# A change to a kernel

A Trainium2 kernel in Tile. Each change is traced through the code before it is run; then its result is given, and at the end why.

## The inputs

From the reference program:

~~~python
D_MODEL = 1024
BATCH = 1
SEQ = 512
DEPTH = 1
MIX_WIDTH = D_MODEL
ATTN_WIDTH = MIX_WIDTH // 2
LRU_WIDTH = MIX_WIDTH - ATTN_WIDTH
DIFF_HEAD_DIM = 64
DIFF_V_DIM = 2 * DIFF_HEAD_DIM
N_DIFF_HEADS = ATTN_WIDTH // DIFF_V_DIM
ROPE_DIM = DIFF_HEAD_DIM // 4
ROPE_THETA = 500000.0
Q_BLOCK = 128
LRU_BLOCKS = 8
LRU_BLOCK_WIDTH = LRU_WIDTH // LRU_BLOCKS
CONV_WIDTH = 4
CONV_PAD = (2, 1)
LRU_C = 8.0
N_DIRS = 2
N_KEYS = 128
N_EXPERTS = N_KEYS * N_KEYS
PEER_HEADS = 8
PEER_TOPK = 16
DIM_KEY = 128
HALF_KEY = DIM_KEY // 2
PEER_BLOCK = 128
PLE_DIM = 256
POS_OFFSET_MAX = 1024
EPS = 1e-6
Q_COLS = N_DIFF_HEADS * 2 * DIFF_HEAD_DIM
K_COLS = N_DIFF_HEADS * 2 * DIFF_HEAD_DIM
V_COLS = N_DIFF_HEADS * DIFF_V_DIM
IN_COLS = Q_COLS + K_COLS + V_COLS + 2 * LRU_WIDTH
kernel_name = "hybrid_diffattn_rglru_peer_encoder"
~~~

The reference program's inputs, by name, type and shape:

~~~text
x: float32 [1, 512, 1024]
p: float32 [1, 1, 512, 256]
positions: int32 [1, 512]
norm_mix_g: float32 [1, 1024]
w_in: float32 [1, 1024, 2560]
lambda_q1: float32 [1, 64]
lambda_k1: float32 [1, 64]
lambda_q2: float32 [1, 64]
lambda_k2: float32 [1, 64]
diff_norm_g: float32 [1, 128]
conv_w: float32 [1, 4, 512]
conv_b: float32 [1, 512]
lru_wa: float32 [1, 2, 8, 64, 64]
lru_ba: float32 [1, 2, 512]
lru_wx: float32 [1, 2, 8, 64, 64]
lru_bx: float32 [1, 2, 512]
lru_lambda: float32 [1, 2, 512]
lru_norm_g: float32 [1, 512]
w_out: float32 [1, 1024, 1024]
norm_ffn_g: float32 [1, 1024]
peer_wq: float32 [1, 1024, 1024]
peer_keys1: float32 [1, 128, 64]
peer_keys2: float32 [1, 128, 64]
peer_u: float32 [1, 16384, 1024]
peer_v: float32 [1, 16384, 1024]
norm_ple_g: float32 [1, 1024]
ple_w_gate: float32 [1, 1024, 1024]
ple_w_proj: float32 [1, 256, 1024]
final_norm_g: float32 [1024]
~~~

## The kernel

This version passes the check below.

~~~python
import math
from contextlib import ExitStack
import numpy as np
import concourse.bass as bass
import concourse.tile as tile
from concourse import mybir
from concourse.masks import make_identity
from concourse._compat import with_exitstack
F32 = mybir.dt.float32
R = mybir.dt.float32r
BF = mybir.dt.bfloat16
I32 = mybir.dt.int32
U32 = mybir.dt.uint32
AF = mybir.ActivationFunctionType
ALU = mybir.AluOpType
AX = mybir.AxisListType
PSUM = bass.MemoryType.PSUM
P = 128
D = 1024
DK = D // P
T = 512
NT = T // P
EPS = 1e-6
HEADS = 8
K = 16
ROPE_THETA = 500000.0
LAMBDA_INIT = 0.8 - 0.6 * math.exp(-0.3 * 0)
NEG = -3.0e38
ND_U, ND_V = 3, 3
TB = 16
GBUFS = 4
BG_U, BG_V, SIDE = 3.4, 1.8, 0.3
C_MIX, C_FFN, C_PLE, C_CW, C_CB, C_BA, C_BX, C_LAM, C_LNG, C_DNG = 0, 8, 16, 24, 40, 44, 52, 60, 68, 72
N_VEC = 73
ROW_LEN = [K // (a + 1) for a in range(K)]
ROW_START = [sum(ROW_LEN[:a]) for a in range(K)]
NCAND = sum(ROW_LEN)
@with_exitstack
def trunk(ctx, tc, x, xT, pT, pos, w_lru, w_qkv, w_out, w_q, keys, wab, w_gate, w_proj,
          vec, row, ut, u, v, out, dbg=None):
    nc = tc.nc
    const = ctx.enter_context(tc.tile_pool(name="const", bufs=1))
    ident = const.tile([P, P], F32, name="ident")
    make_identity(nc, ident)
    ones = const.tile([P, P], F32, name="ones")
    nc.gpsimd.memset(ones, 1.0)
    vc = const.tile([P, N_VEC], F32, name="vc")
    nc.sync.dma_start(vc, vec)
    dng = const.tile([P, 1], F32, name="dng")
    nc.vector.tensor_scalar(dng, vc[:, C_DNG:C_DNG + 1], 1.0 - LAMBDA_INIT, None, op0=ALU.mult)
    h = const.tile([P, NT, D], F32, name="h")
    rstd = const.tile([P, 4, NT], F32, name="rstd")
    def col(c):
        return vc[:, c:c + 1]
    def split(src, hi, lo, scale=None):
        nc.scalar.activation(hi, src, AF.Copy, scale=1.0 if scale is None else scale)
        if scale is None:
            nc.vector.tensor_sub(lo, src, hi.bitcast(F32))
        else:
            nc.vector.scalar_tensor_tensor(lo, src, scale, hi.bitcast(F32), op0=ALU.mult, op1=ALU.subtract)
    def mm3(ps, lh, ll, rh, rl, first, last):
        nc.tensor.matmul(ps, lhsT=lh, rhs=rh, start=first, stop=False)
        nc.tensor.matmul(ps, lhsT=lh, rhs=rl, start=False, stop=False)
        nc.tensor.matmul(ps, lhsT=ll, rhs=rh, start=False, stop=last)
    def rsqrt_mean(dst, ss, n):
        nc.vector.tensor_scalar(dst, ss, 1.0 / n, EPS, op0=ALU.mult, op1=ALU.add)
        nc.scalar.activation(dst, dst, AF.Sqrt)
        nc.vector.reciprocal(dst, dst)
    def bcast_rows(pool, ps, cols):
        for i, c in enumerate(cols):
            dg = pool.tile([P, P], F32, tag="diag", name="dg", bufs=2)
            nc.vector.tensor_scalar(dg, ident, c, None, op0=ALU.mult)
            nc.tensor.matmul(ps[:, i * P:(i + 1) * P], lhsT=ones, rhs=dg, start=True, stop=True)
    with ExitStack() as st:
        res = st.enter_context(tc.tile_pool(name="res", bufs=1))
        wk = st.enter_context(tc.tile_pool(name="wk", bufs=2))
        mm = st.enter_context(tc.tile_pool(name="mm", bufs=4, space=PSUM))
        tr = st.enter_context(tc.tile_pool(name="tr", bufs=2, space=PSUM))
        rc = st.enter_context(tc.tile_pool(name="rc", bufs=2, space=PSUM))
        qk = res.tile([P, NT, D], F32, name="qk")
        vh = res.tile([P, NT, T], R, name="vh")
        vl = res.tile([P, NT, T], R, name="vl")
        sq8 = res.tile([P, 64], F32, name="sq8")
        s1 = ExitStack()
        ga = s1.enter_context(tc.tile_pool(name="ga", bufs=1))
        uc = ga.tile([P, 4, T], F32, name="uc")
        gz = ga.tile([P, 4, T], F32, name="gz")
        gates = ga.tile([P, 16, T], F32, name="gates")
        av = ga.tile([P, 8, T], F32, name="av")
        sx = ExitStack()
        ra = sx.enter_context(tc.tile_pool(name="ra", bufs=1, side="right"))
        wr = sx.enter_context(tc.tile_pool(name="wr", bufs=2, side="right"))
        xgh = ra.tile([P, DK, T], R, name="xgh")
        xgl = ra.tile([P, DK, T], R, name="xgl")
        def lru_w(ct):
            w = wr.tile([P, DK, P], F32, tag="w", name="w", bufs=3)
            nc.sync.dma_start(w, w_lru[ct])
            wh = wr.tile([P, DK, P], R, tag="wh", name="wh")
            wl = wr.tile([P, DK, P], R, tag="wl", name="wl")
            split(w, wh, wl)
            return wh, wl
        xrs = []
        for k2 in range(4):
            xr = wr.tile([P, 2, T], F32, tag="w", name="xr", bufs=3)
            nc.sync.dma_start(xr, xT[2 * k2 * P:2 * (k2 + 1) * P, :].rearrange("(k p) t -> p k t", p=P))
            for kk in range(2):
                k = 2 * k2 + kk
                split(xr[:, kk, :], xgh[:, k, :], xgl[:, k, :], scale=col(C_MIX + k))
            if k2 == 0:
                wnext = lru_w(0)
        for t in range(NT):
            nc.scalar.dma_start(h[:, t, :], x[t * P:(t + 1) * P, :])
            nc.scalar.activation(gates[:, 12:14, :].rearrange("p a b -> p (a b)"), h[:, t, :], AF.Square,
                                 accum_out=rstd[:, 3, t:t + 1])
        rsqrt_mean(rstd[:, 0, :], rstd[:, 3, :], D)
        rb = ra.tile([P, T], F32, name="rb")
        sp = res.tile([P, 8], F32, name="sp")
        spz = res.tile([P, 8], F32, name="spz")
        spw = res.tile([P, 8], F32, name="spw")
        ncl = res.tile([P, 2, 8], F32, name="ncl")
        lam = res.tile([P, 4], F32, name="lam")
        sin = res.tile([P, NT, 8], F32, name="sin")
        cos = res.tile([P, NT, 8], F32, name="cos")
        def rates():
            lam8 = vc[:, C_LAM:C_LAM + 8]
            nc.vector.scalar_tensor_tensor(sp, lam8, -1.0, lam8, op0=ALU.mult, op1=ALU.min)
            nc.scalar.activation(spz, sp, AF.Exp)
            nc.vector.tensor_scalar(spw, spz, 2.0, None, op0=ALU.add)
            nc.vector.reciprocal(spw, spw)
            nc.vector.tensor_mul(spz, spz, spw)
            nc.vector.tensor_mul(spw, spz, spz)
            nc.vector.memset(sp, 1.0 / 21.0)
            for n in range(19, -1, -2):
                nc.vector.tensor_mul(sp, sp, spw)
                nc.vector.tensor_scalar(sp, sp, 1.0 / n, None, op0=ALU.add)
            nc.vector.tensor_mul(sp, sp, spz)
            nc.vector.tensor_scalar(spz, lam8, -1.0, 0.0, op0=ALU.mult, op1=ALU.max)
            nc.vector.scalar_tensor_tensor(sp, sp, 2.0, spz, op0=ALU.mult, op1=ALU.add)
            nc.vector.tensor_scalar(ncl[:, 0, :], sp, -8.0, None, op0=ALU.mult)
            nc.vector.tensor_scalar(ncl[:, 1, :], sp, 8.0, None, op0=ALU.mult)
            lamv = wk.tile([P, 4, 64], F32, name="lamv", bufs=1)
            nc.sync.dma_start(lamv, row[:, 0:256].to_broadcast([P, 256]).rearrange("p (a b) -> p a b", a=4))
            for m in range(2):
                nc.vector.tensor_mul(lamv[:, 2 * m, :], lamv[:, 2 * m, :], lamv[:, 2 * m + 1, :])
                nc.vector.reduce_sum(lam[:, m:m + 1], lamv[:, 2 * m, :], axis=AX.X)
            nc.scalar.activation(lam[:, 0:2], lam[:, 0:2], AF.Exp)
            nc.vector.tensor_sub(lam[:, 2:3], lam[:, 1:2], lam[:, 0:1])
            nc.vector.tensor_scalar(lam[:, 2:3], lam[:, 2:3], LAMBDA_INIT, None, op0=ALU.subtract)
        def rotary():
            posi = wk.tile([P, NT], I32, name="posi", bufs=1)
            nc.sync.dma_start(posi, pos)
            posf = wk.tile([P, NT], F32, name="posf", bufs=1)
            nc.vector.tensor_copy(posf, posi)
            invf = wk.tile([P, 8], F32, name="invf", bufs=1)
            for i in range(8):
                nc.gpsimd.memset(invf[:, i:i + 1], float(np.float32(ROPE_THETA ** (-2.0 * i / 16.0))))
            ang = wk.tile([P, NT, 8], F32, name="ang", bufs=1)
            nc.vector.tensor_tensor(ang, posf[:, :, None].to_broadcast([P, NT, 8]),
                                    invf[:, None, :].to_broadcast([P, NT, 8]), op=ALU.mult)
            rnd = wk.tile([P, NT, 8], F32, name="rnd", bufs=1)
            magic = 12582912.0
            nc.vector.tensor_scalar(rnd, ang, 1.0 / (2.0 * math.pi), magic, op0=ALU.mult, op1=ALU.add)
            nc.vector.tensor_scalar(rnd, rnd, magic, None, op0=ALU.subtract)
            tp = 2.0 * math.pi
            c1 = math.floor(tp * 2 ** 8) / 2 ** 8
            c2 = math.floor((tp - c1) * 2 ** 20) / 2 ** 20
            c3 = tp - c1 - c2
            for c in (c1, c2, c3):
                nc.vector.scalar_tensor_tensor(ang, rnd, -c, ang, op0=ALU.mult, op1=ALU.add)
            lim = 3.1415925
            nc.vector.tensor_scalar(ang, ang, lim, -lim, op0=ALU.min, op1=ALU.max)
            nc.scalar.activation(sin, ang, AF.Sin)
            nc.vector.scalar_tensor_tensor(ang, ang, -1.0, ang, op0=ALU.mult, op1=ALU.min)
            nc.vector.tensor_scalar(ang, ang, math.pi / 2, None, op0=ALU.add)
            nc.scalar.activation(cos, ang, AF.Sin)
        for ct in range(8):
            wh, wl = wnext
            if ct < 7:
                wnext = lru_w(ct + 1)
            ps = mm.tile([P, T], F32, tag="mm", name="ps")
            for k in range(DK):
                mm3(ps, wh[:, k, :], wl[:, k, :], xgh[:, k, :], xgl[:, k, :], k == 0, k == DK - 1)
            if ct == 0:
                psr = tr.tile([P, T], F32, tag="tr", name="psr")
                bcast_rows(wk, psr, [rstd[:, 0, t:t + 1] for t in range(NT)])
                nc.scalar.copy(rb, psr)
            if ct < 4:
                wa = wr.tile([P, 4, P], F32, tag="wa", name="wa")
                nc.sync.dma_start(wa, wab[ct])
                wah = wr.tile([P, 4, P], R, tag="wah", name="wah")
                wal = wr.tile([P, 4, P], R, tag="wal", name="wal")
                split(wa, wah, wal)
                up = wr.tile([P, T + 4], F32, tag="up", name="up", bufs=1)
                nc.gpsimd.memset(up, 0.0)
                nc.vector.tensor_mul(up[:, 2:T + 2], ps, rb)
                nc.scalar.activation(uc[:, ct, :], up[:, 0:T], AF.Identity,
                                     scale=col(C_CW + ct), bias=col(C_CB + ct))
                for k in range(1, 4):
                    nc.vector.scalar_tensor_tensor(uc[:, ct, :], up[:, k:k + T], col(C_CW + 4 * k + ct),
                                                   uc[:, ct, :], op0=ALU.mult, op1=ALU.add)
                uh = wr.tile([P, T], R, tag="uh", name="uh", bufs=1)
                ul = wr.tile([P, T], R, tag="ul", name="ul", bufs=1)
                split(uc[:, ct, :], uh, ul)
                for da in range(4):
                    i = da * 4 + ct
                    psg = rc.tile([P, T], F32, tag="rc", name="psg")
                    mm3(psg, wah[:, da, :], wal[:, da, :], uh, ul, True, True)
                    bias = (C_BA, C_BX)[da % 2] + (da // 2) * 4 + ct
                    nc.scalar.activation(gates[:, i, :], psg, AF.Sigmoid, bias=col(bias))
            else:
                nc.vector.tensor_mul(gz[:, ct - 4, :], ps, rb)
                if ct == 5:
                    rates()
                if ct == 6:
                    rotary()
        late_mix = []
        def recurrence():
            for ct in range(4):
                nc.scalar.activation(gz[:, ct, :], gz[:, ct, :], AF.Gelu_apprx_tanh)
            yield
            for dc in range(8):
                i = (dc // 4) * 8 + dc % 4
                nc.scalar.activation(av[:, dc, :], gates[:, i, :], AF.Exp, scale=ncl[:, 0, dc:dc + 1])
                nc.scalar.activation(gates[:, i, :], gates[:, i, :], AF.Tanh, scale=ncl[:, 1, dc:dc + 1])
                tmp = wk.tile([P, T], F32, tag="tmp", name="tmp")
                nc.vector.tensor_mul(tmp, av[:, dc, :], av[:, dc, :])
                nc.vector.scalar_tensor_tensor(gates[:, i, :], tmp, 1.0, gates[:, i, :], op0=ALU.add, op1=ALU.mult)
                nc.vector.tensor_mul(gates[:, i + 4, :], gates[:, i + 4, :], uc[:, dc % 4, :])
                yield
            for dc in range(8):
                i = (dc // 4) * 8 + dc % 4
                nc.scalar.activation(gates[:, i, :], gates[:, i, :], AF.Sqrt)
                nc.vector.tensor_mul(gates[:, i, :], gates[:, i, :], gates[:, i + 4, :])
                a_, b_, o_ = av[:, dc, :], gates[:, i, :], gates[:, i + 4, :]
                if dc >= 4:
                    a_, b_, o_ = a_[:, ::-1], b_[:, ::-1], o_[:, ::-1]
                nc.vector.tensor_tensor_scan(o_, a_, b_, 0.0, op0=ALU.mult, op1=ALU.add)
                yield
            for ct in range(4):
                nc.vector.tensor_add(gates[:, ct, :], gates[:, 4 + ct, :], gates[:, 12 + ct, :])
                nc.vector.tensor_mul(gates[:, ct, :], gates[:, ct, :], gz[:, ct, :])
                nc.scalar.activation(gz[:, ct, :], gates[:, ct, :], AF.Square)
                yield
        rg = recurrence()
        for blk in range(3):
            accs = []
            for t in range(NT):
                pst = mm.tile([P, T], F32, tag="mm", name="pst")
                accs.append(pst)
            for k2 in range(4):
                w2 = wr.tile([P, 2, T], F32, tag="w", name="w2", bufs=3)
                nc.sync.dma_start(w2, w_qkv[blk, :, 2 * k2:2 * k2 + 2, :])
                wh2 = wr.tile([P, 2, T], R, tag="wh", name="wh2")
                wl2 = wr.tile([P, 2, T], R, tag="wl", name="wl2")
                split(w2, wh2, wl2)
                for kk in range(2):
                    k = 2 * k2 + kk
                    for t in range(NT):
                        mm3(accs[t], xgh[:, k, t * P:(t + 1) * P], xgl[:, k, t * P:(t + 1) * P],
                            wh2[:, kk, :], wl2[:, kk, :], k == 0, k == DK - 1)
                for _ in range(2):
                    next(rg, None)
            for t in range(NT):
                rs = rstd[:, 0, t:t + 1]
                if blk < 2:
                    nc.scalar.activation(qk[:, t, blk * T:(blk + 1) * T], accs[t], AF.Copy, scale=rs)
                else:
                    split(accs[t], vh[:, t, :], vl[:, t, :], scale=rs)
                if blk == 1:
                    g = qk[:, t, :].rearrange("p (g d) -> p g d", d=64)
                    x1, x2 = g[:, :, 0:8], g[:, :, 8:16]
                    cb = cos[:, t, None, :].to_broadcast([P, 16, 8])
                    sb = sin[:, t, None, :].to_broadcast([P, 16, 8])
                    rt = wk.tile([P, 4, 16, 8], F32, tag="tmp", name="rt")
                    nc.vector.tensor_mul(rt[:, 0], x1, cb)
                    nc.vector.tensor_mul(rt[:, 1], x2, sb)
                    nc.vector.tensor_mul(rt[:, 2], x2, cb)
                    nc.vector.tensor_mul(rt[:, 3], x1, sb)
                    nc.vector.tensor_sub(x1, rt[:, 0], rt[:, 1])
                    nc.vector.tensor_add(x2, rt[:, 2], rt[:, 3])
        for _ in rg:
            pass
        sx.close()
        mx = st.enter_context(tc.tile_pool(name="mx", bufs=1, side="right", reuse_waits="tile"))
        mixh = mx.tile([P, DK, T], R, name="mixh")
        mixl = mx.tile([P, DK, T], R, name="mixl")
        for ct in range(4):
            split(gates[:, ct, :], mixh[:, 4 + ct, :], mixl[:, 4 + ct, :], scale=col(C_LNG + ct))
        psq = tr.tile([P, T], F32, tag="tr", name="psq")
        for t in range(NT):
            for ct in range(4):
                nc.tensor.matmul(psq[:, 2 * t:2 * t + 2], lhsT=gz[:, ct, t * P:(t + 1) * P], rhs=ones[:, 0:2],
                                 start=ct == 0, stop=ct == 3)
        nc.vector.tensor_copy(sq8[:, 0:8], psq[:, 0:8])
        rsqrt_mean(rstd[:, 1, :], sq8[:, 0:8].rearrange("p (t two) -> p t two", two=2)[:, :, 0], 512)
        s1.close()
        at = st.enter_context(tc.tile_pool(name="at", bufs=1, reuse_waits="tile"))
        aw = st.enter_context(tc.tile_pool(name="aw", bufs=2, reuse_waits="tile"))
        wo = st.enter_context(tc.tile_pool(name="wo", bufs=1, side="right", reuse_waits="tile"))
        def wo_load(half):
            woh = wo.tile([P, 4, D], R, tag="woh", name="woh")
            wol = wo.tile([P, 4, D], R, tag="wol", name="wol")
            for k in range(4):
                w = wo.tile([P, D], F32, tag="w", name="w", bufs=2)
                nc.sync.dma_start(w, w_out[(half * 4 + k) * P:(half * 4 + k + 1) * P, :])
                split(w, woh[:, k, :], wol[:, k, :])
                yield
            yield woh, wol
        def rec_out():
            for x_ in wo_load(1):
                yield
            woh, wol = x_
            for t in range(NT):
                tt = slice(t * P, (t + 1) * P)
                for n in range(2):
                    ns = slice(n * T, (n + 1) * T)
                    psb = rc.tile([P, T], F32, tag="rc", name="psb")
                    for k in range(4):
                        mm3(psb, mixh[:, 4 + k, tt], mixl[:, 4 + k, tt], woh[:, k, ns], wol[:, k, ns], k == 0, k == 3)
                    nc.vector.scalar_tensor_tensor(h[:, t, ns], psb, rstd[:, 1, t:t + 1], h[:, t, ns],
                                                   op0=ALU.mult, op1=ALU.add)
                    yield
        ro = rec_out()
        oT = at.tile([P, 4, T], F32, name="oT")
        rd = at.tile([P, 16], F32, name="rd")
        osq = at.tile([P, 4, T], F32, name="osq")
        for hd in range(4):
            qkh = aw.tile([P, 2, T], R, tag="qkh", name="qkh")
            qkl = aw.tile([P, 2, T], R, tag="qkl", name="qkl")
            for s in range(2):
                pt = tr.tile([P, T], F32, tag="tr", name="pt")
                g = s * 4 + hd
                for t in range(NT):
                    nc.tensor.transpose(pt[:, t * P:(t + 1) * P], qk[:, t, g * P:(g + 1) * P], ident)
                split(pt, qkh[:, s, :], qkl[:, s, :])
            wTh = aw.tile([P, NT, T], R, tag="wTh", name="wTh", bufs=1)
            wTl = aw.tile([P, NT, T], R, tag="wTl", name="wTl", bufs=1)
            for qt in range(NT):
                sm = aw.tile([P, 8], F32, tag="sm", name="sm", bufs=4)
                pe = aw.tile([P, 2, T], F32, tag="pe", name="pe", bufs=3)
                for m in range(2):
                    r0, r1 = m * 64, m * 64 + 64
                    pss = mm.tile([P, T], F32, tag="mm", name="pss")
                    qs = slice(qt * P, (qt + 1) * P)
                    mm3(pss, qkh[r0:r1, 0, qs], qkl[r0:r1, 0, qs], qkh[r0:r1, 1, :], qkl[r0:r1, 1, :], True, True)
                    nc.vector.reduce_max(sm[:, m:m + 1], pss, axis=AX.X)
                    nc.vector.tensor_scalar(sm[:, 2 + m:3 + m], sm[:, m:m + 1], -0.125, None, op0=ALU.mult)
                    nc.scalar.activation(pe[:, m, :], pss, AF.Exp, scale=0.125, bias=sm[:, 2 + m:3 + m],
                                         accum_out=sm[:, 4 + m:5 + m])
                nc.vector.reciprocal(sm[:, 6:8], sm[:, 4:6])
                nc.vector.tensor_mul(sm[:, 7:8], sm[:, 7:8], lam[:, 2:3])
                nc.scalar.activation(pe[:, 1, :], pe[:, 1, :], AF.Copy, scale=sm[:, 7:8])
                nc.vector.scalar_tensor_tensor(pe[:, 0, :], pe[:, 0, :], sm[:, 6:7], pe[:, 1, :],
                                               op0=ALU.mult, op1=ALU.add)
                pw = tr.tile([P, NT, P], F32, tag="tr", name="pw")
                for kt in range(NT):
                    nc.tensor.transpose(pw[:, kt, :], pe[:, 0, kt * P:(kt + 1) * P], ident)
                split(pw, wTh[:, :, qt * P:(qt + 1) * P], wTl[:, :, qt * P:(qt + 1) * P])
                next(ro, None)
            pso = mm.tile([P, T], F32, tag="mm", name="pso")
            hs = slice(hd * P, (hd + 1) * P)
            for kt in range(NT):
                mm3(pso, vh[:, kt, hs], vl[:, kt, hs], wTh[:, kt, :], wTl[:, kt, :], kt == 0, kt == NT - 1)
            nc.scalar.activation(oT[:, hd, :], pso, AF.Copy, scale=1.0)
            nc.scalar.activation(osq[:, hd, :], pso, AF.Square)
        for _ in ro:
            pass
        for x_ in wo_load(0):
            pass
        woh, wol = x_
        pq = tr.tile([P, T], F32, tag="tr", name="pq")
        for i in range(16):
            nc.tensor.matmul(pq[:, 2 * i:2 * i + 2], lhsT=osq[:, i // 4, (i % 4) * P:(i % 4 + 1) * P],
                             rhs=ones[:, 0:2], start=True, stop=True)
        nc.vector.tensor_copy(sq8[:, 0:32], pq[:, 0:32])
        rsqrt_mean(rd, sq8[:, 0:32].rearrange("p (t two) -> p t two", two=2)[:, :, 0], P)
        for hd in range(4):
            pb = tr.tile([P, T], F32, tag="tr", name="pb")
            bcast_rows(wk, pb, [rd[:, 4 * hd + t:4 * hd + t + 1] for t in range(NT)])
            nc.scalar.activation(oT[:, hd, :], oT[:, hd, :], AF.Copy, scale=dng)
            nc.vector.tensor_mul(oT[:, hd, :], oT[:, hd, :], pb)
            split(oT[:, hd, :], mixh[:, hd, :], mixl[:, hd, :])
        for t in range(NT):
            tt = slice(t * P, (t + 1) * P)
            for n in range(2):
                ns = slice(n * T, (n + 1) * T)
                psa = mm.tile([P, T], F32, tag="mm", name="psa")
                for k in range(4):
                    mm3(psa, mixh[:, k, tt], mixl[:, k, tt], woh[:, k, ns], wol[:, k, ns], k == 0, k == 3)
                nc.vector.tensor_add(h[:, t, ns], h[:, t, ns], psa)
    if dbg is not None and "h1" in dbg:
        for t in range(NT):
            nc.sync.dma_start(dbg["h1"][t * P:(t + 1) * P, :], h[:, t, :])
        if "stop" in dbg:
            return
    peer = ctx.enter_context(tc.tile_pool(name="peer", bufs=1))
    dram = ctx.enter_context(tc.tile_pool(name="dram", bufs=1, space=bass.MemoryType.DRAM))
    NU, NV = ND_U * P, ND_V * P
    NTB = NV // TB
    gd = dram.tile([NTB, P, P * TB], F32, name="gd")
    ld = dram.tile([P, P, NU], F32, name="ld")
    x2g = peer.tile([P, NT - ND_U, D], F32, name="x2g")
    qidx = peer.tile([P, NT - ND_U, P], I32, name="qidx")
    qidxv = peer.tile([P, NT - ND_V, P], I32, name="qidxv")
    qg = peer.tile([P, NT, P], F32, name="qg")
    gx = ctx.enter_context(ExitStack())
    gp = gx.enter_context(tc.tile_pool(name="gp", bufs=GBUFS))
    pss = ctx.enter_context(ExitStack())
    psu = pss.enter_context(tc.tile_pool(name="psu", bufs=2, space=PSUM))
    ux = ExitStack()
    xp = ux.enter_context(tc.tile_pool(name="xp", bufs=1))
    x2h = xp.tile([P, DK, T], R, name="x2h")
    x2l = xp.tile([P, DK, T], R, name="x2l")
    up = ux.enter_context(tc.tile_pool(name="up", bufs=2, reuse_waits="tile"))
    def u_load(j):
        ur = up.tile([P, DK, P], F32, tag="ur", name="ur", bufs=3)
        nc.sync.dma_start(ur, ut[j])
        return ur
    def u_split(ur):
        uh = up.tile([P, DK, P], R, tag="uh", name="uh")
        ul = up.tile([P, DK, P], R, tag="ul", name="ul")
        split(ur, uh, ul)
        return uh, ul
    def u_mm(uhl):
        uh, ul = uhl
        psl = psu.tile([P, NU], F32, tag="psl", name="psl")
        for k in range(DK):
            mm3(psl, uh[:, k, :], ul[:, k, :], x2h[:, k, 0:NU], x2l[:, k, 0:NU], k == 0, k == DK - 1)
        lg = up.tile([P, NU], F32, tag="lg", name="lg", bufs=3)
        nc.scalar.activation(lg, psl, AF.Gelu_apprx_tanh)
        return lg
    e0 = ExitStack()
    bp = e0.enter_context(tc.tile_pool(name="bp", bufs=1, side="right"))
    iota = bp.tile([P, P], F32, name="iota")
    nc.gpsimd.iota(iota, pattern=[[1, P]], base=0, channel_multiplier=0, allow_small_or_imprecise_dtypes=True)
    iob = bp.tile([P, K], BF, name="iob")
    nc.vector.tensor_copy(iob, iota[:, 0:K])
    starts = bp.tile([P, K], BF, name="starts")
    dstart = bp.tile([P, K], BF, name="dstart")
    for a in range(K):
        nc.gpsimd.memset(starts[:, a:a + 1], float(ROW_START[a]))
        nc.gpsimd.memset(dstart[:, a:a + 1], float(ROW_START[a] - (ROW_START[a - 1] if a else 0)))
    qh = bp.tile([P, HEADS, T], R, name="qh")
    ql = bp.tile([P, HEADS, T], R, name="ql")
    kh = bp.tile([P, 2 * P], R, name="kh")
    kl = bp.tile([P, 2 * P], R, name="kl")
    psb = e0.enter_context(tc.tile_pool(name="psb", bufs=2, space=PSUM))
    with ExitStack() as st:
        nw = st.enter_context(tc.tile_pool(name="nw", bufs=2, side="right"))
        frow = nw.tile([P, D], F32, name="frow", bufs=1)
        nc.sync.dma_start(frow, row[:, 256:256 + D].to_broadcast([P, D]))
        x2 = nw.tile([P, NT, D], F32, name="x2", bufs=1)
        for t in range(NT):
            jk = nw.tile([P, D], F32, tag="junk", name="jk", bufs=1)
            nc.scalar.activation(jk, h[:, t, :], AF.Square, accum_out=rstd[:, 3, t:t + 1])
            rsqrt_mean(rstd[:, 2, t:t + 1], rstd[:, 3, t:t + 1], D)
            nc.scalar.activation(x2[:, t, :], h[:, t, :], AF.Copy, scale=rstd[:, 2, t:t + 1])
        for k in range(DK):
            pt = psb.tile([P, T], F32, tag="tr", name="pt")
            for t in range(NT):
                nc.tensor.transpose(pt[:, t * P:(t + 1) * P], x2[:, t, k * P:(k + 1) * P], ident)
            split(pt, x2h[:, k, :], x2l[:, k, :], scale=col(C_FFN + k))
        for hd in range(HEADS):
            w = nw.tile([P, DK, P], F32, tag="w", name="w", bufs=3)
            nc.sync.dma_start(w, w_q[hd])
            wh = nw.tile([P, DK, P], R, tag="wh", name="wh")
            wl = nw.tile([P, DK, P], R, tag="wl", name="wl")
            split(w, wh, wl)
            ps = psb.tile([P, T], F32, tag="mm", name="ps", bufs=2)
            for k in range(DK):
                mm3(ps, wh[:, k, :], wl[:, k, :], x2h[:, k, :], x2l[:, k, :], k == 0, k == DK - 1)
            split(ps, qh[:, hd, :], ql[:, hd, :])
        kr = nw.tile([P, 2 * P], F32, name="kr", bufs=1)
        nc.sync.dma_start(kr, keys)
        split(kr, kh, kl)
        for t in range(ND_U, NT):
            nc.vector.tensor_mul(x2g[:, t - ND_U, :], x2[:, t, :], frow)
    bw = e0.enter_context(tc.tile_pool(name="bw", bufs=2, side="right", reuse_waits="tile"))
    def topk(t, res):
        tt = slice(t * P, (t + 1) * P)
        v12 = bw.tile([P, 2, HEADS, K], F32, tag="v12", name="v12", bufs=1)
        i12 = bw.tile([P, 2, HEADS, K], U32, tag="i12", name="i12", bufs=1)
        for hd in range(HEADS):
            pk = psb.tile([P, 2, P], F32, tag="tr", name="pk")
            mm3(pk, qh[:, hd, tt], ql[:, hd, tt], kh, kl, True, True)
            sc = bw.tile([P, 2, P], F32, tag="sc", name="sc")
            nc.scalar.copy(sc, pk)
            for f in range(2):
                s8 = sc[:, f, :]
                va, vb = v12[:, f, hd, 0:8], v12[:, f, hd, 8:16]
                nc.vector.max(va, s8)
                nc.vector.max_index(i12[:, f, hd, 0:8], va, s8)
                nc.vector.match_replace(s8, va, s8, NEG)
                nc.vector.max(vb, s8)
                nc.vector.max_index(i12[:, f, hd, 8:16], vb, s8)
                yield 1.0
        cand = bw.tile([P, HEADS, NCAND], F32, tag="cand", name="cand", bufs=1)
        a = 0
        while a < K:
            b = a + 1
            while b < K and ROW_LEN[b] == ROW_LEN[a]:
                b += 1
            n, ln = b - a, ROW_LEN[a]
            dst = cand[:, :, ROW_START[a]:ROW_START[a] + n * ln]
            if n > 1:
                dst = dst.rearrange("p h (n l) -> p h n l", l=ln)
                nc.vector.tensor_tensor(dst, v12[:, 0, :, a:b, None].to_broadcast([P, HEADS, n, ln]),
                                        v12[:, 1, :, None, 0:ln].to_broadcast([P, HEADS, n, ln]), op=ALU.add)
            else:
                nc.vector.tensor_tensor(dst, v12[:, 0, :, a:b].to_broadcast([P, HEADS, ln]),
                                        v12[:, 1, :, 0:ln], op=ALU.add)
            a = b
        yield 1.0
        tv = bw.tile([P, HEADS, K], F32, tag="tv", name="tv", bufs=1)
        tp_ = bw.tile([P, HEADS, K], U32, tag="tp", name="tp_", bufs=1)
        for hd in range(HEADS):
            c = cand[:, hd, :]
            va, vb = tv[:, hd, 0:8], tv[:, hd, 8:16]
            nc.vector.max(va, c)
            nc.vector.max_index(tp_[:, hd, 0:8], va, c)
            nc.vector.match_replace(c, va, c, NEG)
            nc.vector.max(vb, c)
            nc.vector.max_index(tp_[:, hd, 8:16], vb, c)
            if hd % 2:
                yield 1.2
        g = qg[:, t, :].rearrange("p (h k) -> p h k", h=HEADS)
        nc.vector.tensor_tensor(g, tv, tv[:, :, 0:1].to_broadcast([P, HEADS, K]), op=ALU.subtract)
        nc.scalar.activation(g, g, AF.Exp)
        gs = bw.tile([P, HEADS, 2], F32, tag="gs", name="gs")
        nc.vector.reduce_sum(gs[:, :, 0:1], g, axis=AX.X)
        nc.vector.reciprocal(gs[:, :, 1:2], gs[:, :, 0:1])
        nc.vector.tensor_tensor(g, g, gs[:, :, 1:2].to_broadcast([P, HEADS, K]), op=ALU.mult)
        yield 0.8
        S4 = [P, HEADS, K, K]
        H3 = [P, HEADS, K]
        tpb = bw.tile(H3, BF, tag="tpb", name="tpb", bufs=1)
        nc.vector.tensor_copy(tpb, tp_)
        i1f = bw.tile(H3, BF, tag="i1f", name="i1f", bufs=1)
        nc.vector.tensor_copy(i1f, i12[:, 0])
        i2b = bw.tile(H3, BF, tag="i2b", name="i2b", bufs=1)
        nc.vector.tensor_copy(i2b, i12[:, 1])
        d1 = bw.tile(H3, BF, tag="d1", name="d1", bufs=1)
        nc.vector.tensor_copy(d1[:, :, 0:1], i1f[:, :, 0:1])
        nc.vector.tensor_sub(d1[:, :, 1:K], i1f[:, :, 1:K], i1f[:, :, 0:K - 1])
        ge = bw.tile(S4, BF, tag="ge", name="ge", bufs=1)
        pr = bw.tile(S4, BF, tag="pr", name="pr", bufs=1)
        p8 = bw.tile([P, HEADS, K, 8], BF, tag="p8", name="p8", bufs=1)
        e1 = bw.tile(H3, F32, tag="e1", name="e1")
        e2 = bw.tile(H3, F32, tag="e2", name="e2")
        bq = bw.tile(H3, F32, tag="bq", name="bq", bufs=1)
        bqb = bw.tile(H3, BF, tag="bqb", name="bqb", bufs=1)
        def total(dst, src):
            nc.vector.tensor_add(p8, src[:, :, :, 0:8], src[:, :, :, 8:16])
            nc.vector.reduce_sum(dst, p8, axis=AX.X)
        nc.vector.tensor_tensor(ge, tpb[:, :, :, None].to_broadcast(S4),
                                starts[:, None, None, :].to_broadcast(S4), op=ALU.is_ge)
        yield 2.5
        nc.vector.tensor_tensor(pr, ge, d1[:, :, None, :].to_broadcast(S4), op=ALU.mult)
        total(e1, pr)
        yield 3
        nc.vector.tensor_tensor(pr, ge, dstart[:, None, None, :].to_broadcast(S4), op=ALU.mult)
        total(bq, pr)
        nc.vector.tensor_sub(bqb, tpb, bq)
        yield 3
        nc.vector.tensor_tensor(ge, bqb[:, :, :, None].to_broadcast(S4),
                                iob[:, None, None, :].to_broadcast(S4), op=ALU.is_equal)
        yield 2.2
        nc.vector.tensor_tensor(pr, ge, i2b[:, :, None, :].to_broadcast(S4), op=ALU.mult)
        total(e2, pr)
        yield 3
        f1, f2 = e1.rearrange("p h k -> p (h k)"), e2.rearrange("p h k -> p (h k)")
        if t >= ND_U:
            nc.vector.scalar_tensor_tensor(bq, e1, 128.0, e2, op0=ALU.mult, op1=ALU.add)
            nc.vector.tensor_copy(qidx[:, t - ND_U, :], bq.rearrange("p h k -> p (h k)"))
        if t >= ND_V:
            nc.vector.scalar_tensor_tensor(bq, e2, 128.0, e1, op0=ALU.mult, op1=ALU.add)
            nc.vector.tensor_copy(qidxv[:, t - ND_V, :], bq.rearrange("p h k -> p (h k)"))
        res.append((f1, f2))
        yield 0.8
    def build(t, f1, f2):
        trs = []
        for i, src in enumerate((f1, f2, qg[:, t, :])):
            pt = psb.tile([P, P], F32, tag="tr", name="ptt")
            nc.tensor.transpose(pt, src, ident)
            sT = bw.tile([P, P], F32, tag=f"sT{i}", name="sT", bufs=1)
            nc.scalar.copy(sT, pt)
            trs.append(sT)
        S3 = [P, 8, P]
        for b in range(P // TB):
            sg = bw.tile([P, P, TB], F32, tag="sg", name="sg")
            for q8 in range(0, TB, 8):
                t0 = b * TB + q8
                o1 = bw.tile(S3, F32, tag="o1", name="o1")
                nc.vector.tensor_tensor(o1, iota[:, None, :].to_broadcast(S3),
                                        trs[0][:, t0:t0 + 8, None].to_broadcast(S3), op=ALU.is_equal)
                o2 = bw.tile(S3, F32, tag="o2", name="o2")
                nc.vector.tensor_tensor(o2, iota[:, None, :].to_broadcast(S3),
                                        trs[1][:, t0:t0 + 8, None].to_broadcast(S3), op=ALU.is_equal)
                for q in range(0, 8, 4):
                    pg = psb.tile([P, 4, P], F32, tag="pg", name="pg", bufs=2)
                    for i in range(q, q + 4):
                        nc.scalar.activation(o2[:, i, :], o2[:, i, :], AF.Copy, scale=trs[2][:, t0 + i:t0 + i + 1])
                        nc.tensor.matmul(pg[:, i - q, :], lhsT=o1[:, i, :], rhs=o2[:, i, :], start=True, stop=True)
                    nc.scalar.copy(sg[:, :, q8 + q:q8 + q + 4].rearrange("p j t -> p t j"), pg)
                yield 2.2
            nc.scalar.dma_start(gd[t * (P // TB) + b], sg.rearrange("p j t -> p (j t)"))
    def u_rows(t, act, lo, hi):
        for k in range(lo, hi):
            rr = gp.tile([P, D], F32, tag="rr", name="rr")
            nc.gpsimd.indirect_dma_start(out=rr, out_offset=None, in_=u,
                                         in_offset=bass.IndirectOffsetOnAxis(ap=qidx[:, t - ND_U, k:k + 1], axis=0))
            jk = gp.tile([P, D], F32, tag="jk", name="jk", bufs=1)
            nc.vector.tensor_tensor_reduce(jk, rr, x2g[:, t - ND_U, :], 1.0, 0.0, ALU.mult, ALU.add, act[:, k:k + 1])
            yield 1.15
        nc.scalar.activation(act[:, lo:hi], act[:, lo:hi], AF.Gelu_apprx_tanh)
        nc.vector.tensor_mul(qg[:, t, lo:hi], qg[:, t, lo:hi], act[:, lo:hi])
    def v_rows(t, lo, hi):
        for k in range(lo, hi):
            rr = gp.tile([P, D], F32, tag="rr", name="rr")
            nc.gpsimd.indirect_dma_start(out=rr, out_offset=None, in_=v,
                                         in_offset=bass.IndirectOffsetOnAxis(ap=qidxv[:, t - ND_V, k:k + 1], axis=0))
            nc.vector.scalar_tensor_tensor(h[:, t, :], rr, qg[:, t, k:k + 1], h[:, t, :],
                                           op0=ALU.mult, op1=ALU.add)
            yield 1.15
    def early(ts):
        for t in ts:
            res = []
            yield from topk(t, res)
            if t < ND_U:
                yield from build(t, *res[0])
            elif t < ND_V:
                act = gp.tile([P, P], F32, tag="act", name="act", bufs=1)
                yield from u_rows(t, act, 0, P)
                yield from build(t, *res[0])
    def rows():
        for t in range(ND_V, NT):
            act = gp.tile([P, P], F32, tag="act", name="act", bufs=1)
            for c in range(0, P, 16):
                yield from u_rows(t, act, c, c + 16)
                yield from v_rows(t, c, c + 16)
    def beside(main, side, ratio):
        debt = 0.0
        for c in main:
            yield c
            debt += c * ratio
            while debt > 0:
                d = next(side, None)
                if d is None:
                    break
                debt -= d
                yield d
    class Background:
        def __init__(self, gen):
            self.gen, self.debt, self.done = gen, 0.0, False
        def run(self, us):
            self.debt += us
            while self.debt > 0 and not self.done:
                c = next(self.gen, None)
                if c is None:
                    self.done = True
                else:
                    self.debt -= c
    side = rows()
    first = list(range(NT - 1, ND_V - 1, -1))
    rest = [t for t in range(NT - 1, -1, -1) if t < ND_V]
    bg = Background(early(first))
    bg.run(1e9)
    bg = Background(beside(early(rest), side, SIDE))
    nxt = u_split(u_load(0))
    for j in range(P):
        cur = nxt
        if j + 1 < P:
            nxt = u_split(u_load(j + 1))
        lg = u_mm(cur)
        nc.scalar.dma_start(ld[j], lg)
        bg.run(BG_U)
    bg.run(1e9)
    e0.close()
    ux.close()
    vx = ctx.enter_context(ExitStack())
    vp = vx.enter_context(tc.tile_pool(name="vp", bufs=2, side="right", reuse_waits="tile"))
    psv = pss.enter_context(tc.tile_pool(name="psv", bufs=1, space=PSUM, reuse_waits="tile"))
    acc = [[psv.tile([P, T], F32, name=f"acc{t}{n}") for n in range(2)] for t in range(ND_V)]
    JC, LC = 8, 4
    chunk = {}
    def v_load(j):
        vr = vp.tile([P, D], F32, tag="vr", name="vr", bufs=3)
        nc.sync.dma_start(vr, v[j * P:(j + 1) * P, :])
        if j % JC == 0:
            gc = vp.tile([P, NTB, JC, TB], F32, tag="gc", name="gc")
            nc.sync.dma_start(gc, gd[:, :, j * TB:(j + JC) * TB].rearrange("b p (j t) -> p b j t", t=TB))
            chunk["g"] = gc
        if j % LC == 0:
            lc = vp.tile([P, LC, NU], F32, tag="lc", name="lc")
            nc.sync.dma_start(lc, ld[j:j + LC].rearrange("j p t -> p j t"))
            chunk["l"] = lc
        return vr, chunk["g"][:, :, j % JC, :], chunk["l"][:, j % LC, :]
    def v_prep(vr, gj, lg):
        vh = vp.tile([P, D], R, tag="vh", name="vh")
        vl = vp.tile([P, D], R, tag="vl", name="vl")
        split(vr, vh, vl)
        am = vp.tile([P, NTB, TB], F32, tag="am", name="am")
        nbu = NU // TB
        nc.vector.tensor_mul(am[:, 0:nbu, :], lg.rearrange("p (b t) -> p b t", t=TB), gj[:, 0:nbu, :])
        if NV > NU:
            nc.vector.tensor_copy(am[:, nbu:, :], gj[:, nbu:, :])
        am = am.rearrange("p b t -> p (b t)")
        ah = vp.tile([P, NV], R, tag="ah", name="ah")
        al = vp.tile([P, NV], R, tag="al", name="al")
        split(am, ah, al)
        return vh, vl, ah, al
    def v_mm(j, vh, vl, ah, al):
        for t in range(ND_V):
            tt = slice(t * P, (t + 1) * P)
            for n in range(2):
                ns = slice(n * T, (n + 1) * T)
                mm3(acc[t][n], ah[:, tt], al[:, tt], vh[:, ns], vl[:, ns], j == 0, j == P - 1)
    wt = ctx.enter_context(tc.tile_pool(name="wt", bufs=1, reuse_waits="tile"))
    wgh = wt.tile([P, DK, D], R, name="wgh")
    wgl = wt.tile([P, DK, D], R, name="wgl")
    pp = wt.tile([P, NT, D], F32, name="pp")
    gple = wt.tile([P, D], F32, name="gple")
    gfin = wt.tile([P, D], F32, name="gfin")
    def prepare():
        nc.sync.dma_start(gple, row[:, 256 + D:256 + 2 * D].to_broadcast([P, D]))
        nc.sync.dma_start(gfin, row[:, 256 + 2 * D:256 + 3 * D].to_broadcast([P, D]))
        for t in range(NT):
            for n in range(2):
                ns = slice(n * T, (n + 1) * T)
                psp = psu.tile([P, T], F32, tag="psl", name="psp")
                ph, pl = wgh[:, 0:2, 0:T], wgl[:, 0:2, 0:T]
                wph, wpl = wgh[:, 2:4, :], wgl[:, 2:4, :]
                if t == 0 and n == 0:
                    for k in range(2):
                        w = gp.tile([P, D], F32, tag="rr", name="w")
                        nc.sync.dma_start(w[:, 0:T], pT[k * P:(k + 1) * P, :])
                        split(w[:, 0:T], ph[:, k, :], pl[:, k, :])
                        w = gp.tile([P, D], F32, tag="rr", name="w")
                        nc.sync.dma_start(w, w_proj[k * P:(k + 1) * P, :])
                        split(w, wph[:, k, :], wpl[:, k, :])
                        yield 1.8
                tt = slice(t * P, (t + 1) * P)
                for k in range(2):
                    mm3(psp, ph[:, k, tt], pl[:, k, tt], wph[:, k, ns], wpl[:, k, ns], k == 0, k == 1)
                nc.scalar.copy(pp[:, t, ns], psp)
                yield 0.5
        for k in range(DK):
            w = gp.tile([P, D], F32, tag="rr", name="w")
            nc.sync.dma_start(w, w_gate[k * P:(k + 1) * P, :])
            split(w, wgh[:, k, :], wgl[:, k, :])
            yield 1.2
    def finish(t, pool, tag, psp, ptag):
        sm = wt.tile([P, 4], F32, tag="sm", name="sm", bufs=2)
        x3 = pool.tile([P, D], F32, tag=tag, name="x3")
        nc.scalar.activation(x3, h[:, t, :], AF.Square, accum_out=sm[:, 0:1])
        rsqrt_mean(sm[:, 1:2], sm[:, 0:1], D)
        nc.vector.scalar_tensor_tensor(x3, h[:, t, :], sm[:, 1:2], gple, op0=ALU.mult, op1=ALU.mult)
        yield 1.5
        x3h = pool.tile([P, DK, P], R, tag=tag, name="x3h")
        x3l = pool.tile([P, DK, P], R, tag=tag, name="x3l")
        for k2 in range(2):
            pt = psp.tile([P, 4, P], F32, tag=ptag, name="pt")
            for k in range(4):
                nc.tensor.transpose(pt[:, k, :], x3[:, (4 * k2 + k) * P:(4 * k2 + k + 1) * P], ident)
            split(pt, x3h[:, 4 * k2:4 * k2 + 4, :], x3l[:, 4 * k2:4 * k2 + 4, :])
            yield 0.7
        sg = pool.tile([P, D], F32, tag=tag, name="sg")
        for n in range(2):
            ns = slice(n * T, (n + 1) * T)
            psg = psp.tile([P, T], F32, tag=ptag, name="psg")
            for k in range(DK):
                mm3(psg, x3h[:, k, :], x3l[:, k, :], wgh[:, k, ns], wgl[:, k, ns], k == 0, k == DK - 1)
            nc.scalar.activation(sg[:, ns], psg, AF.Sigmoid)
            nc.vector.tensor_mul(sg[:, ns], sg[:, ns], pp[:, t, ns])
            nc.vector.tensor_add(h[:, t, ns], h[:, t, ns], sg[:, ns])
            yield 1.2
        nc.scalar.activation(sg, h[:, t, :], AF.Square, accum_out=sm[:, 2:3])
        rsqrt_mean(sm[:, 3:4], sm[:, 2:3], D)
        nc.vector.scalar_tensor_tensor(sg, h[:, t, :], sm[:, 3:4], gfin, op0=ALU.mult, op1=ALU.mult)
        nc.sync.dma_start(out[t * P:(t + 1) * P, :], sg)
        yield 1.5
    def late():
        yield from side
        yield from prepare()
        for t in range(ND_V, NT):
            yield from finish(t, gp, "rr", psu, "psl")
    bg = Background(late())
    vld = v_load(0)
    vn = v_prep(*vld)
    for j in range(P):
        vcur = vn
        if j + 1 < P:
            vn = v_prep(*v_load(j + 1))
        v_mm(j, *vcur)
        bg.run(BG_V)
    bg.run(1e9)
    vx.close()
    tl = ctx.enter_context(tc.tile_pool(name="tl", bufs=6, side="right", reuse_waits="tile"))
    for t in range(ND_V):
        for n in range(2):
            ns = slice(n * T, (n + 1) * T)
            nc.vector.tensor_add(h[:, t, ns], h[:, t, ns], acc[t][n])
    pss.close()
    pst = ctx.enter_context(tc.tile_pool(name="pst", bufs=6, space=PSUM, reuse_waits="tile"))
    gens = [finish(t, tl, "tl", pst, "pt") for t in range(ND_V)]
    for t in range(ND_V):
        for _ in gens[t]:
            pass
def layout(i):
    c = np.ascontiguousarray
    def f(name):
        return np.asarray(i[name])
    x = f("x")[0]
    w_in = f("w_in")[0]
    k1, k2 = f("peer_keys1")[0], f("peer_keys2")[0]
    keys = np.zeros((P, 2 * P), x.dtype)
    keys[0:64, 0:P] = k1.T
    keys[64:P, P:2 * P] = k2.T
    wab = np.zeros((P, 2, 2, 4, P), x.dtype)
    for d in range(2):
        for a, nm in enumerate(("lru_wa", "lru_wx")):
            w = f(nm)[0, d]
            for ct in range(4):
                wab[0:64, d, a, ct, 0:64] = w[2 * ct]
                wab[64:P, d, a, ct, 64:P] = w[2 * ct + 1]
    def pc(a):
        return a.reshape(-1, P).T
    vec = np.concatenate([
        pc(f("norm_mix_g")[0]), pc(f("norm_ffn_g")[0]), pc(f("norm_ple_g")[0]),
        pc(f("conv_w")[0]), pc(f("conv_b")[0]), pc(f("lru_ba")[0]), pc(f("lru_bx")[0]),
        pc(f("lru_lambda")[0]), pc(f("lru_norm_g")[0]), pc(f("diff_norm_g")[0])], axis=1)
    row = np.concatenate([f("lambda_q1")[0], f("lambda_k1")[0], f("lambda_q2")[0], f("lambda_k2")[0],
                          f("norm_ffn_g")[0], f("norm_ple_g")[0], f("final_norm_g")])[None]
    return {
        "x": c(x),
        "xT": c(x.T),
        "pT": c(f("p")[0, 0].T),
        "pos": c(f("positions")[0].reshape(NT, P).T),
        "w_lru": c(w_in[:, 1536:].reshape(DK, P, 8, P).transpose(2, 1, 0, 3)),
        "w_qkv": c(w_in[:, :1536].reshape(DK, P, 3, T).transpose(2, 1, 0, 3)),
        "w_out": c(f("w_out")[0]),
        "w_q": c(f("peer_wq")[0].reshape(DK, P, HEADS, P).transpose(2, 1, 0, 3)),
        "keys": keys,
        "wab": c(wab.reshape(P, 4, 4, P).transpose(2, 0, 1, 3)),
        "w_gate": c(f("ple_w_gate")[0]),
        "w_proj": c(f("ple_w_proj")[0]),
        "vec": c(vec),
        "row": c(row),
        "ut": c(f("peer_u")[0].reshape(P, P, DK, P).transpose(1, 3, 2, 0)),
        "u": c(f("peer_u")[0]),
        "v": c(f("peer_v")[0].reshape(P, P, D).transpose(1, 0, 2).reshape(P * P, D)),
    }
def kernel(**inputs):
    import concourse.bacc as _bacc
    from concourse.bass_utils import run_bass_kernel_spmd as _run
    nc = _bacc.Bacc("TRN2", target_bir_lowering=False, num_devices=1)
    arrays, args = {}, []
    for name, a in layout(inputs).items():
        arrays[f"in_{name}_dram"] = a
        args.append(nc.dram_tensor(f"in_{name}_dram", a.shape, mybir.dt.from_np(a.dtype), kind="ExternalInput").ap())
    args.append(nc.dram_tensor("out_0_dram", (T, D), F32, kind="ExternalOutput").ap())
    with tile.TileContext(nc) as tc:
        trunk(tc, *args)
    r = _run(nc, [arrays], core_ids=[0])
    return r.results[0]["out_0_dram"].reshape(1, T, D)
~~~

## The check

Each version is built for the chip and then run in the instruction-level simulator with its race detector on. The run must end, and the outputs must be finite and agree with the reference within bounds. A version can fail by a data race, a semaphore race, a deadlock, NaN or inf, wrong values, a read of memory that it has not written, or a refusal by the build. The simulator fills memory that was never written with NaN and refuses most reads of bytes that still belong to an earlier tile. Tile gives a tile its slot at its first write; tiles of one tag take their slots in the order in which the code first writes them, while other ready work may be reordered; a deadlock over slots is found when the kernel is built.

## Change 1, to the kernel above

~~~diff
--- before.py
+++ after.py
@@ -29,7 +29,7 @@
 ND_U, ND_V = 3, 3
 TB = 16
 GBUFS = 4
-BG_U, BG_V, SIDE = 3.4, 1.8, 0.3
+BG_U, BG_V, SIDE = 3.6, 1.1, 0.55
 C_MIX, C_FFN, C_PLE, C_CW, C_CB, C_BA, C_BX, C_LAM, C_LNG, C_DNG = 0, 8, 16, 24, 40, 44, 52, 60, 68, 72
 N_VEC = 73
 ROW_LEN = [K // (a + 1) for a in range(K)]
@@ -586,24 +586,33 @@
             nc.scalar.copy(sT, pt)
             trs.append(sT)
         S3 = [P, 8, P]
-        for b in range(P // TB):
-            sg = bw.tile([P, P, TB], F32, tag="sg", name="sg")
-            for q8 in range(0, TB, 8):
-                t0 = b * TB + q8
-                o1 = bw.tile(S3, F32, tag="o1", name="o1")
-                nc.vector.tensor_tensor(o1, iota[:, None, :].to_broadcast(S3),
-                                        trs[0][:, t0:t0 + 8, None].to_broadcast(S3), op=ALU.is_equal)
-                o2 = bw.tile(S3, F32, tag="o2", name="o2")
-                nc.vector.tensor_tensor(o2, iota[:, None, :].to_broadcast(S3),
-                                        trs[1][:, t0:t0 + 8, None].to_broadcast(S3), op=ALU.is_equal)
-                for q in range(0, 8, 4):
-                    pg = psb.tile([P, 4, P], F32, tag="pg", name="pg", bufs=2)
-                    for i in range(q, q + 4):
-                        nc.scalar.activation(o2[:, i, :], o2[:, i, :], AF.Copy, scale=trs[2][:, t0 + i:t0 + i + 1])
-                        nc.tensor.matmul(pg[:, i - q, :], lhsT=o1[:, i, :], rhs=o2[:, i, :], start=True, stop=True)
-                    nc.scalar.copy(sg[:, :, q8 + q:q8 + q + 4].rearrange("p j t -> p t j"), pg)
-                yield 2.2
-            nc.scalar.dma_start(gd[t * (P // TB) + b], sg.rearrange("p j t -> p (j t)"))
+        def hot(t0):
+            o1 = bw.tile(S3, F32, tag="o1", name="o1")
+            nc.vector.tensor_tensor(o1, iota[:, None, :].to_broadcast(S3),
+                                    trs[0][:, t0:t0 + 8, None].to_broadcast(S3), op=ALU.is_equal)
+            o2 = bw.tile(S3, F32, tag="o2", name="o2")
+            nc.vector.tensor_tensor(o2, iota[:, None, :].to_broadcast(S3),
+                                    trs[1][:, t0:t0 + 8, None].to_broadcast(S3), op=ALU.is_equal)
+            for i in range(8):
+                nc.scalar.activation(o2[:, i, :], o2[:, i, :], AF.Copy, scale=trs[2][:, t0 + i:t0 + i + 1])
+            return o1, o2
+        o12 = hot(0)
+        yield 2.3
+        for t0 in range(0, P, 8):
+            if t0 % TB == 0:
+                sg = bw.tile([P, P, TB], F32, tag="sg", name="sg")
+            o1, o2 = o12
+            if t0 + 8 < P:
+                o12 = hot(t0 + 8)
+            for q in range(0, 8, 4):
+                pg = psb.tile([P, 4, P], F32, tag="pg", name="pg", bufs=2)
+                for i in range(q, q + 4):
+                    nc.tensor.matmul(pg[:, i - q, :], lhsT=o1[:, i, :], rhs=o2[:, i, :], start=True, stop=True)
+                s0 = t0 % TB + q
+                nc.scalar.copy(sg[:, :, s0:s0 + 4].rearrange("p j t -> p t j"), pg)
+            if (t0 + 8) % TB == 0:
+                nc.scalar.dma_start(gd[(t * P + t0) // TB], sg.rearrange("p j t -> p (j t)"))
+            yield 2.3
     def u_rows(t, act, lo, hi):
         for k in range(lo, hi):
             rr = gp.tile([P, D], F32, tag="rr", name="rr")
@@ -622,16 +631,32 @@
             nc.vector.scalar_tensor_tensor(h[:, t, :], rr, qg[:, t, k:k + 1], h[:, t, :],
                                            op0=ALU.mult, op1=ALU.add)
             yield 1.15
-    def early(ts):
-        for t in ts:
-            res = []
-            yield from topk(t, res)
-            if t < ND_U:
-                yield from build(t, *res[0])
-            elif t < ND_V:
-                act = gp.tile([P, P], F32, tag="act", name="act", bufs=1)
-                yield from u_rows(t, act, 0, P)
-                yield from build(t, *res[0])
+    def weave(*gens):
+        spent = [[0.0, i, g] for i, g in enumerate(gens)]
+        while spent:
+            m = min(spent)
+            c = next(m[2], None)
+            if c is None:
+                spent.remove(m)
+            else:
+                m[0] += c
+                yield c
+    def early():
+        res = {t: [] for t in range(NT)}
+        for t in range(NT - 1, ND_V - 1, -1):
+            yield from topk(t, res[t])
+        yield from beside(making(res), side, SIDE)
+    def making(res):
+        yield from topk(0, res[0])
+        for t in range(ND_U):
+            if t + 1 < ND_V:
+                yield from weave(build(t, *res[t][0]), topk(t + 1, res[t + 1]))
+            else:
+                yield from build(t, *res[t][0])
+        for t in range(ND_U, ND_V):
+            act = gp.tile([P, P], F32, tag="act", name="act", bufs=1)
+            yield from u_rows(t, act, 0, P)
+            yield from build(t, *res[t][0])
     def rows():
         for t in range(ND_V, NT):
             act = gp.tile([P, P], F32, tag="act", name="act", bufs=1)
@@ -661,11 +686,7 @@
                 else:
                     self.debt -= c
     side = rows()
-    first = list(range(NT - 1, ND_V - 1, -1))
-    rest = [t for t in range(NT - 1, -1, -1) if t < ND_V]
-    bg = Background(early(first))
-    bg.run(1e9)
-    bg = Background(beside(early(rest), side, SIDE))
+    bg = Background(early())
     nxt = u_split(u_load(0))
     for j in range(P):
         cur = nxt
@@ -750,7 +771,7 @@
             split(w, wgh[:, k, :], wgl[:, k, :])
             yield 1.2
     def finish(t, pool, tag, psp, ptag):
-        sm = wt.tile([P, 4], F32, tag="sm", name="sm", bufs=2)
+        sm = wt.tile([P, 4], F32, tag="sm", name="sm", bufs=4)
         x3 = pool.tile([P, D], F32, tag=tag, name="x3")
         nc.scalar.activation(x3, h[:, t, :], AF.Square, accum_out=sm[:, 0:1])
         rsqrt_mean(sm[:, 1:2], sm[:, 0:1], D)
@@ -795,7 +816,7 @@
         bg.run(BG_V)
     bg.run(1e9)
     vx.close()
-    tl = ctx.enter_context(tc.tile_pool(name="tl", bufs=6, side="right", reuse_waits="tile"))
+    tl = ctx.enter_context(tc.tile_pool(name="tl", bufs=12, side="right", reuse_waits="tile"))
     for t in range(ND_V):
         for n in range(2):
             ns = slice(n * T, (n + 1) * T)
@@ -803,9 +824,8 @@
     pss.close()
     pst = ctx.enter_context(tc.tile_pool(name="pst", bufs=6, space=PSUM, reuse_waits="tile"))
     gens = [finish(t, tl, "tl", pst, "pt") for t in range(ND_V)]
-    for t in range(ND_V):
-        for _ in gens[t]:
-            pass
+    while gens:
+        gens = [g for g in gens if next(g, None) is not None]
 def layout(i):
     c = np.ascontiguousarray
     def f(name):
~~~

### Trace

**1. The diff, hunk by hunk.**
- `BG_U, BG_V, SIDE` become 3.6, 1.1, 0.55. Only the interleaving of traced work changes.
- `build`: a new helper `hot(t0)` makes `o1`, `o2` and scales `o2`. The loop goes over `t0` in steps of 8 and prefetches one `hot`. Tags `o1`, `o2` and `sg` (two bufs each) and `pg` (two banks); the `gd` index is rewritten.
- `weave`, a new `early()` and `making(res)`: `topk(t + 1)` is mixed with `build(t)`. Shared: the `psb` tag `tr`, the `bw` tags, `qg`.
- The driver: one `Background(early())`; `first`, `rest` and the first full drain go.
- `sm` bufs 2 to 4, `tl` bufs 6 to 12.
- The last three `finish` generators run round robin. Shared: tags `tl`, `sm`, PSUM tag `pt`.

**2. `build`, first trips.** `hot(0)` writes `o1`, `o2` in slot 0. At t0 = 0, `sg` is requested, `o12` is read, and `hot(8)` takes slot 1. Matmuls for q = 0 and q = 4 read `o1[:, 0..7, :]` of slot 0 into two `pg` tiles, each copied at once to `sg` columns s0 = 0 and 4. At t0 = 8, `hot(16)` needs slot 0. Are its readers already in the code? Yes: the eight matmuls of t0 = 0 precede it, and their `pg` tiles were drained before it. So that wait points backwards.

Does the scalar queue lock up, with eight `AF.Copy` of the next group ahead of the `pg` copies of this one? Those eight need `o2` of t0 + 8 from the vector engine, which needs the matmuls of t0 - 8, which need `pg` copies already earlier on the scalar queue. No edge points forward.

**3. `sg` and `gd`.** At t0 = 8, s0 = 8 and 12, so all 16 columns of `sg` are written, and (8 + 8) % 16 == 0 sends `gd[(t * 128 + 8) // 16]` = `gd[8t]`. Middle trip t0 = 56: index 8t + 3. Last, t0 = 120: `hot(128)` is skipped by `if t0 + 8 < P`, and the index is 8t + 7. For t = 2 that is 23, and `NTB` = 384 / 16 = 24. All 24 blocks get a write, the same as the old `t * (P // TB) + b`. The third `sg` waits for the first one's DMA, issued earlier.

Scaling all eight rows of `o2` ahead of the matmuls gives the same products: each row `i` is scaled once by `trs[2][:, t0 + i:t0 + i + 1]`.

**4. `weave` as Python.** `spent` entries are `[cost, i, g]`. On equal cost, `i` differs, so generators are never compared. `spent.remove(m)` finds `m`, since no other entry has its `i`. Every yield is a positive number, so `None` means the end.

Is `res[t][0]` present when unpacked? For t = 0, `yield from topk(0, res[0])` has finished. For t = 1, the first weave loops until both generators end, so `res[1]` is filled. At t = 2, `t + 1 < ND_V` is 3 < 3, false, and plain `build` runs. `range(ND_U, ND_V)` is empty.

**5. Can `topk(t + 1)` overwrite what `build(t)` reads?** `f1`, `f2` are views of `e1`, `e2`, which have the pool's two bufs. First-write order is e1(3), e1(0), e1(1), e1(2). At the first weave both costs are 0.0 and `min` takes i = 0, so `build(0)` runs first and its transposes of `f1`, `f2`, `qg[:, 0, :]` come before any line of `topk(1)`. e1(1) takes e1(3)'s slot, whose last readers are the `qidx` and `qidxv` lines of `topk(3)`. e1(2) takes e1(0)'s, already transposed.

The one-buf tags (`v12`, `cand`, `ge`, `bq`) are used by one `topk` at a time. `sT0..2`, one buf, belong to one `build` at a time; the next build's write follows the last `hot` in code order. `topk(t + 1)` writes only `qg[:, t + 1, :]`.

**6. PSUM tag `tr`, shared by `pk` and `ptt`.** Each is followed directly by `nc.scalar.copy(sc, pk)` or `nc.scalar.copy(sT, pt)` with no yield between. No generator parks while it holds an undrained bank. Banks in this phase: `psl` 2, `tr` 2, `mm` 2, `pg` 2, eight as before. Same-bank pairs of matmul and scalar copy within one tile carry Tile's dependencies.

**7. Is `side` started before its indices exist?** `u_rows(3, ...)` reads `qidx[:, 0, k]`, `v_rows` reads `qidxv`. In `early`, `yield from topk(t, res[t])` for t = 3 ends before `beside(making(res), side, SIDE)` is entered, so both and `qg[:, 3, :]` are traced before the first gather. `x2g` was written before the `nw` pool closed.

**8. Dropping the first full drain.** `topk(3)` now is traced among the `u_mm` groups. Its operands `qh`, `ql`, `kh`, `kl` are complete, and `bw` is open until `e0.close()`. Costs: `topk` about 37, `build` 17 × 2.3 = 39, so `making` is about 229 and `side` gets about 126 of 294. `bg.run(1e9)` drains what the 128 × 3.6 leave, before `e0.close()`. The unfinished `side` holds `act` in `gp`, which stays open, and resumes in `late()`. Nothing in it reads `bw` or `up`.

With `BG_V` = 1.1, 128 trips give 141 of roughly 195 in `late()`; the second `bg.run(1e9)` finishes it before `vx.close()`.

**9. The round robin at the end.** Trip 1: three `x3`, three `sm`. Trip 2: each takes `x3h` and `x3l`, nine `tl` slots. After the second transposes, three `sg` make twelve, equal to `bufs=12`, so no `tl` slot is ever reused. `sm`: t = 3 used one in `late()`, then t = 0, 1, 2 use the other three of four. A parked generator therefore blocks nobody there.

`pt` has six banks for `pt` and `psg` tiles. Each is read by `split`, or by the Sigmoid, before the next yield, so reuse points backwards. Six banks replace the eight freed by `pss.close()`; the `acc` adds into `h` are traced before that.

Space: `tl` is 12 × 4 KiB = 48 KiB on the right, where the closed `vp` held about 73 KiB. `sm` grows by two tiny tiles. For `tl` there is no limit near.

Data: `h[:, t, :]`, `pp[:, t, ns]` and `out` rows are distinct per t; `wgh`, `gple`, `gfin` are only read. `sg` halves are both written by the Sigmoid before being multiplied, and `x3` is full before the transposes.

**10. Legality.** No new kind of instruction appears: the same broadcast compares, copies and matmuls with 128 columns in one bank. `pg` quarters each use a closed group, `start=True, stop=True`. The Trainium skill's PSUM page says a first matmul clears written-bits over the bank, not data, so four closed groups in one bank keep their values.

**11. Weighing.** No fault is found. The riskiest access is the first write of e1(t + 1) beside `build(t)`; it is closed by the transposes running first under `min(spent)` and by two bufs. Next is the twelve-slot `tl` count, which matches exactly. The remaining doubt is the scheduler's handling of the denser mix. The version is expected to pass.

Verdict before the run: it passes the check (chance of passing: 88 in 100).

### Result

The version passed the check.

## Why change 1 passed

A near version deadlocked:

~~~text
DeadlockException: Deadlock detected!
Tile sm_14599 (needed by I-14601, InstActivation from kernel.py::776) is waiting for a slot of tag 'sm' (without tag= or offset=, a tile's tag is its name) of pool 'wt' (bufs=2); all of that tag's slots are held by sm_14585, sm_14592.
If the tiles on a line above must be live at the same time, raise bufs= for their tag or give some of them another tag.
  line 882, in kernel: with tile.TileContext(nc) as tc:
~~~

From that version to this one:

~~~diff
--- before.py
+++ after.py
@@ -772,5 +772,5 @@
             yield 1.2
     def finish(t, pool, tag, psp, ptag):
-        sm = wt.tile([P, 4], F32, tag="sm", name="sm", bufs=2)
+        sm = wt.tile([P, 4], F32, tag="sm", name="sm", bufs=4)
         x3 = pool.tile([P, D], F32, tag=tag, name="x3")
         nc.scalar.activation(x3, h[:, t, :], AF.Square, accum_out=sm[:, 0:1])
@@ -817,5 +817,5 @@
     bg.run(1e9)
     vx.close()
-    tl = ctx.enter_context(tc.tile_pool(name="tl", bufs=6, side="right", reuse_waits="tile"))
+    tl = ctx.enter_context(tc.tile_pool(name="tl", bufs=12, side="right", reuse_waits="tile"))
     for t in range(ND_V):
         for n in range(2):
~~~

The easiest place to break is the new round robin over `gens`. Its first trip opens three `sm` tiles, and each stays live until `nc.vector.scalar_tensor_tensor(sg, h[:, t, :], sm[:, 3:4], gfin, ...)` in the last trip. `bufs=4` on `sm` gives each its own slot, and `bufs=12` on `tl` covers 3 × (x3, x3h, x3l, sg) = 12 tiles.

The near version had `bufs=2`. Its message names sm_14599 waiting at an InstActivation while sm_14585 and sm_14592 hold both slots: t = 2 behind t = 0 and 1, at the `AF.Square` with `accum_out=sm[:, 0:1]`, which the diff's numbering (`sm` on line 774) puts on line 776. That instruction also makes the first write of t = 2's `x3`. Tiles of tag `tl` are first written in code order, so `x3h` of t = 0 comes after it, t = 0 cannot finish, and its `sm` is never released. The rule comes from the check's text; the cycle from code and message.

The older kernel was safe with 2 because it ran `for _ in gens[t]` to its end before the next. Which of the two raised counts suffices alone is not run; the message blames `sm` only.

On a chip. No chip run of this version is shown, and a pass in the simulator leaves that open.

The trace in hindsight. The forecast was right. Step 9 decided it: three `sm` live at once against four slots, and twelve `tl` tiles against twelve. It did not follow what two `sm` slots would do.

Step 8 is false where `bg.run(1e9)` "drains what the 128 × 3.6 leave". `topk(3)` 37.1, `making` 228.6 and its share of `side` 125.7 make about 391, and 128 × 3.6 = 460.8, so `early()` ends inside the loop and nothing is left.

The other counts recount correctly: 17 × 2.3 = 39.1, 294 for `side`, 73 KiB for `vp`, block 23 of 24.

The result settles, for the build and simulator, the doubt over "the scheduler's handling of the denser mix" and the unsummed space.

To carry over. When generators that ran one after another are interleaved, count per tag the tiles live at once across all of them against `bufs`. Also check whether the blocked first write stands ahead, in a second tag, of tiles that the slot holders still need.
